# A change to a kernel

A Trainium2 kernel in Tile for eight cores. Each change is traced through the code before it is run; then its result is given, and at the end why.

## The inputs

From the reference program:

~~~python
D_MODEL = 1024
BATCH = 1
SEQ = 2048
DEPTH = 1
D_MIX = D_MODEL
HEAD_DIM = 64
ATTN_WIDTH = D_MIX // 2
ATTN_HEADS = ATTN_WIDTH // HEAD_DIM
CONV_DIM = D_MIX - ATTN_WIDTH
CONV_GROUPS = 8
CONV_K = 3
D_FF = 2816
BLOCK_Q = 128
EPS = 1e-6
N_MOD = 6
IN_SPLITS = (ATTN_WIDTH, 2 * ATTN_WIDTH, 3 * ATTN_WIDTH, 3 * ATTN_WIDTH + ATTN_HEADS,
             3 * ATTN_WIDTH + ATTN_HEADS + CONV_DIM, 3 * ATTN_WIDTH + ATTN_HEADS + 2 * CONV_DIM)
D_IN = 3 * ATTN_WIDTH + ATTN_HEADS + 3 * CONV_DIM
kernel_name = "hymba_fox_shortconv_convffn_adaln"
_drawn_inputs = setup_float32
def setup_float32(seed: int = 0) -> dict:
    key = jax.random.key(0)
    ks = jax.random.split(key, 16)
    f32 = jnp.float32
    nrm = lambda k, shape, std: jax.random.normal(k, shape, f32) * std
    return {
        "x": nrm(ks[0], (BATCH, SEQ, D_MODEL), 1.0),
        "c": nrm(ks[1], (BATCH, D_MODEL), 1.0),
        "w_ada": nrm(ks[2], (DEPTH, D_MODEL, N_MOD * D_MODEL), 0.5 * D_MODEL ** -0.5),
        "b_ada": nrm(ks[3], (DEPTH, N_MOD * D_MODEL), 0.02),
        "norm1_g": 1.0 + nrm(ks[4], (DEPTH, D_MODEL), 0.02),
        "w_in": nrm(ks[5], (DEPTH, D_MODEL, D_IN), D_MODEL ** -0.5),
        "b_forget": jax.random.uniform(ks[6], (DEPTH, ATTN_HEADS), f32, 1.0, 4.0),
        "q_norm_g": 1.0 + nrm(ks[7], (DEPTH, HEAD_DIM), 0.02),
        "k_norm_g": 1.0 + nrm(ks[8], (DEPTH, HEAD_DIM), 0.02),
        "conv_mix_w": nrm(ks[9], (DEPTH, CONV_K, CONV_DIM), CONV_K ** -0.5),
        "w_out": nrm(ks[10], (DEPTH, D_MIX, D_MODEL), D_MIX ** -0.5),
        "norm2_g": 1.0 + nrm(ks[11], (DEPTH, D_MODEL), 0.02),
        "w_up": nrm(ks[12], (DEPTH, D_MODEL, 2 * D_FF), D_MODEL ** -0.5),
        "ffn_conv_w": nrm(ks[13], (DEPTH, CONV_K, 2 * D_FF), CONV_K ** -0.5),
        "w_down": nrm(ks[14], (DEPTH, D_FF, D_MODEL), D_FF ** -0.5),
    }
def setup_float32(seed=0):
    import zlib
    import numpy as np
    out = dict(_drawn_inputs(seed))
    spreads = {}
    factors = {'norm1_g': 6.038,
     'q_norm_g': 200.0,
     'k_norm_g': 200.0,
     'norm2_g': 63.172,
     'b_forget': 57.136}
    for name, (base, spread) in spreads.items():
        noise = np.random.default_rng([zlib.crc32(name.encode()), seed]).standard_normal(out[name].shape)
        drawn = base * np.exp(spread * noise) if base else spread * noise
        out[name] = __import__('jax').numpy.asarray(drawn.astype(out[name].dtype))
    for name, factor in factors.items():
        out[name] = (out[name] * factor).astype(out[name].dtype)
    return out
def setup_inputs():
    return {k: jnp.asarray(v).astype(jnp.bfloat16) for k, v in setup_float32(0).items()}
~~~

## The kernel

This version passes the check below.

~~~python
import itertools
import numpy as np
import concourse.bass as bass
import concourse.tile as tile
from concourse import mybir
BF = mybir.dt.bfloat16
F32 = mybir.dt.float32
ACT = mybir.ActivationFunctionType
ALU = mybir.AluOpType
AX = mybir.AxisListType
GROUPS = [list(range(8))]
EPS = 1e-6
NEG = -1e30
NF = 22
NA = 4
def input_shard_spec():
    return {}
def kernel(tc, ins, outs):
    nc = tc.nc
    V, S, G, PE = nc.vector, nc.scalar, nc.gpsimd, nc.tensor
    pid = nc.partition_id()
    out = outs[0]
    x = ins["x"][0]
    w_in = ins["w_in"][0]
    w_up = ins["w_up"][0]
    w_down = ins["w_down"][0]
    w_out = ins["w_out"][0]
    S.preload_act_table_set("natural_log_exp_and_others")
    with (
        tc.sbuf_pool(name="wts", bufs=1) as wp,
        tc.sbuf_pool(name="keep", bufs=1) as kp,
        tc.psum_pool(name="ps", bufs=2) as pp,
    ):
        NB = [6, 6, 6, 4]
        RO = 73728
        R1 = RO + 16384
        wr = wp.tile([128, 8, 385], BF, name="wr", offset=RO)
        xt = [wp.tile([128, 1024], BF, name=f"xt{p}", offset=RO + 6176 + 2048 * p) for p in range(2)]
        xsend = [wp.tile([128, 4, 128], BF, name=f"xsend{p}", offset=RO + 10272 + 1024 * p) for p in range(4)]
        wada = [
            wp.tile([128, 8, 256], BF, name="wadaA", offset=R1 + 32768),
            wp.tile([128, 8, 512], BF, name="wadaB", offset=R1 + 32768 + 4096),
        ]
        XTh = [wp.tile([128, 8, 4, 128], BF, name=f"XT{p}", offset=R1 + 8192 * p) for p in range(4)]
        def XT(p, k, sl):
            return XTh[2 * p + k // 4][:, sl, k % 4, :]
        ident = kp.tile([128, 128], BF, name="ident")
        M1 = kp.tile([128, 512], F32, name="M1")
        M2 = kp.tile([128, 128], BF, name="M2")
        U = kp.tile([128, 128], F32, name="U")
        onesf = kp.tile([128, 128], F32, name="onesf")
        ones = kp.tile([128, 128], BF, name="ones")
        bones = kp.tile([128, 128], BF, name="bones")
        onesd = kp.tile([128, 128], BF, name="onesd")
        V.memset(ones[:], 1.0)
        V.memset(onesd[:], 1.0 / 1024)
        V.memset(onesf[:], 1.0)
        V.memset(bones[:], 0.0)
        V.memset(bones[0:64, 0:64], 1.0)
        V.memset(bones[64:128, 64:128], 1.0)
        G.affine_select(out=ident[:], in_=ones[:], pattern=[[-1, 128]], compare_op=ALU.is_equal, fill=0.0, base=0, channel_multiplier=1)
        V.memset(M1[:], 0.0)
        V.memset(M2[:], 0.0)
        G.affine_select(out=M2[:], in_=M2[:], pattern=[[1, 128]], compare_op=ALU.is_ge, fill=NEG, base=0, channel_multiplier=-1)
        G.affine_select(out=M1[:, 384:512], in_=M1[:, 384:512], pattern=[[-1, 128]], compare_op=ALU.is_ge, fill=NEG, base=0, channel_multiplier=1)
        G.affine_select(out=U[:], in_=onesf[:], pattern=[[1, 128]], compare_op=ALU.is_ge, fill=0.0, base=0, channel_multiplier=-1)
        mods1 = kp.tile([128, 8, 2], F32, name="mods1")
        mods2 = kp.tile([128, 8, 4], F32, name="mods2")
        m1f = mods1[:].rearrange("p r j -> p (r j)")
        m2f = mods2[:].rearrange("p r j -> p (r j)")
        xTr = [kp.tile([128, 8, 130], BF, name=f"xTr{p}") for p in range(2)]
        mixs = [kp.tile([128, 8, 130], BF, name=f"mixs{p}") for p in range(2)]
        mixr = [kp.tile([128, 8, 130], BF, name=f"mixr{p}") for p in range(2)]
        pvA = kp.tile([128, 22], F32, name="pvA")
        pvB = kp.tile([128, 14], F32, name="pvB")
        a1 = kp.tile([128, 8], F32, name="a1")
        a2 = kp.tile([128, 8], F32, name="a2")
        fcf = kp.tile([128, 3, 44], F32, name="fcf")
        epst = kp.tile([128, 1], F32, name="epst")
        V.memset(epst[:], EPS)
        with tc.sbuf_pool(name="ph1", bufs=1) as p1:
            SC = wp.tile([128, 10, 512], BF, name="SC", offset=49152)
            xh = SC[0:4, 8:10, :].rearrange("p a b -> p (a b)")
            xhat = [SC[:, 4 + 2 * p:6 + 2 * p, :].rearrange("p a b -> p (a b)") for p in range(2)]
            ws = p1.tile([128, 8, 385], BF, name="ws")
            prA = p1.tile([22, 128], BF, name="prA")
            prB = p1.tile([14, 128], BF, name="prB")
            V.memset(prB[:], 0.0)
            nc.scalar.dma_start(out=xt[1][:], in_=x[bass.ds(pid * 128 + 1024, 128), :])
            wa4 = ins["w_ada"][0].rearrange("(k p) f -> p k f", p=128)
            bada = ins["b_ada"][0]
            nc.sync.dma_start(out=xt[0][:], in_=x[bass.ds(pid * 128, 128), :])
            nc.sync.dma_start(out=wada[0][:], in_=wa4[:, :, bass.ds(pid * 256, 256)])
            nc.sync.dma_start(out=prA[0:8, :], in_=ins["c"][0].rearrange("(k p) -> k p", p=128))
            nc.sync.dma_start(out=prA[8:16, :], in_=ins["norm1_g"][0].rearrange("(k p) -> k p", p=128))
            nc.sync.dma_start(out=prA[16:18, :], in_=bada[bass.ds(pid * 256, 256)].rearrange("(j p) -> j p", p=128))
            nc.sync.dma_start(out=prA[18:22, :], in_=bada[bass.ds(pid * 512 + 2048, 512)].rearrange("(j p) -> j p", p=128))
            hmt = nc.inline_tensor(np.concatenate([np.zeros((1, 128)), np.ones((7, 128))]).astype(np.float32), name="hmt")
            hrow = p1.tile([1, 128], F32, name="hrow")
            G.dma_start(out=prB[9:10, 0:64], in_=ins["q_norm_g"][0:1, :])
            G.dma_start(out=prB[9:10, 64:128], in_=ins["k_norm_g"][0:1, :])
            G.dma_start(out=prB[8:9, 0:1], in_=ins["b_forget"][0:1, bass.ds(pid, 1)])
            G.dma_start(out=prB[10:13, 0:64], in_=ins["conv_mix_w"][0][:, bass.ds(pid * 64, 64)])
            G.dma_start(out=prB[0:8, :], in_=ins["norm2_g"][0].rearrange("(k p) -> k p", p=128))
            w3 = w_in.rearrange("(k p) f -> p k f", p=128)
            segs = [(0, 0, 64), (512, 64, 64), (2568, 128, 64), (1544, 192, 64), (1024, 256, 64), (2056, 320, 64)]
            for src, dst, n in segs[:4]:
                nc.sync.dma_start(out=wr[:, :, dst:dst + n], in_=w3[:, :, bass.ds(pid * 64 + src, n)])
            nc.sync.dma_start(out=wr[:, :, 384:385], in_=w3[:, :, bass.ds(pid + 1536, 1)])
            for src, dst, n in segs[4:]:
                nc.sync.dma_start(out=wr[:, :, dst:dst + n], in_=w3[:, :, bass.ds(pid * 64 + src, n)])
            ppa = pp.tile([128, 22], BF, name="ppa", tag="m", bufs=2)
            PE.transpose(ppa[:], prA[:], ident[0:22, 0:22])
            V.tensor_copy(pvA[:], ppa[:])
            ce = p1.tile([128, 8], F32, name="ce")
            cact = p1.tile([128, 8], BF, name="cact")
            S.activation(out=ce[:], in_=pvA[:, 0:8], func=ACT.Exp, scale=-1.0)
            V.tensor_scalar(out=ce[:], in0=ce[:], scalar1=1.0, scalar2=None, op0=ALU.add)
            V.reciprocal(ce[:], ce[:])
            V.tensor_tensor(out=cact[:], in0=ce[:], in1=pvA[:, 0:8], op=ALU.mult)
            def xprep(p):
                sqa = SC[:, 2 * p, :]
                sqb = SC[:, 2 * p + 1, :]
                ss = p1.tile([128, 2], F32, name="ss", bufs=2)
                S.activation(out=sqa, in_=xt[p][:, 0:512], func=ACT.Square, accum_out=ss[:, 0:1])
                V.tensor_tensor_reduce(
                    out=sqb, in0=xt[p][:, 512:1024], in1=xt[p][:, 512:1024], scale=1.0 / 1024, scalar=EPS,
                    op0=ALU.mult, op1=ALU.add, accum_out=ss[:, 1:2],
                )
                S.activation(out=ss[:, 0:1], in_=ss[:, 0:1], func=ACT.Ln, scale=1.0 / 1024, bias=ss[:, 1:2])
                S.activation(out=ss[:, 0:1], in_=ss[:, 0:1], func=ACT.Exp, scale=-0.5)
                for h in range(2):
                    V.tensor_scalar(out=xhat[p][:, 512 * h:512 * h + 512], in0=xt[p][:, 512 * h:512 * h + 512], scalar1=ss[:, 0:1], scalar2=None, op0=ALU.mult)
                    pt = pp.tile([128, 512], BF, name="pt", tag="s", bufs=3)
                    for k in range(4):
                        PE.transpose(pt[:, k * 128:k * 128 + 128], xhat[p][:, 512 * h + k * 128:512 * h + k * 128 + 128], ident[:])
                    xs2 = xsend[2 * p + h][:].rearrange("p k f -> p (k f)")
                    if h == 0:
                        S.activation(out=xs2, in_=pt[:], func=ACT.Copy)
                    else:
                        V.tensor_copy(xs2, pt[:])
            wub = [wp.tile([128, 8, 2, 768], BF, name=f"wub{b}", offset=24576 * b) for b in range(3)]
            wu4 = w_up.rearrange("(k p) (h f) -> p k h f", p=128, h=2)
            modl = [p1.tile([128, 2], F32, name="modl1"), p1.tile([128, 4], F32, name="modl2")]
            def ada(g, j0, n):
                pm = pp.tile([128, 512], F32, name="pm", tag="m", bufs=2)
                for j in range(n):
                    for k in range(8):
                        PE.matmul(pm[:, j:j + 1], wada[g][:, k, j * 128:j * 128 + 128], cact[:, k:k + 1], start=(k == 0), stop=(k == 7))
                V.tensor_tensor(out=modl[g][:], in0=pm[:, 0:n], in1=pvA[:, 16 + j0:16 + j0 + n], op=ALU.add)
            bias = p1.tile([128, 3], F32, name="bias")
            zb = p1.tile([128, 1], F32, name="zb")
            dg = p1.tile([64, 3, 64], BF, name="dg")
            gqf = p1.tile([128, 1], F32, name="gqf")
            sh1 = p1.tile([128, 8], BF, name="sh1")
            cc1 = tc.collective(
                replica_groups=GROUPS, shared_outs=[XTh[0][:], XTh[1][:], XTh[2][:], XTh[3][:], mods1[:], mods2[:]], sems=6
            )
            cc = cc1.__enter__()
            if True:
                def send(i, dst, src, pat):
                    return i, dst, cc.remote_dma_broadcast_einops(dst, src, remote_sem=cc.sems[i], repeat=pat)
                def land(h):
                    cc.wait_inc(cc.sems[h[0]], h[2], acquire=[h[1]])
                PX = "R p k f -> S p R k f"
                ada(0, 0, 2)
                h0 = send(0, mods1[:], modl[0][:], "R p j -> S p R j")
                xprep(0)
                h1 = send(1, XTh[0][:], xsend[0][:], PX)
                h2_ = send(2, XTh[1][:], xsend[1][:], PX)
                land(h0)
                V.scalar_tensor_tensor(out=a1[:], in0=m1f[:, 8:16], scalar=1.0, in1=pvA[:, 8:16], op0=ALU.add, op1=ALU.mult)
                V.tensor_copy(sh1[:], m1f[:, 0:8])
                for k in range(8):
                    if k % 2:
                        S.activation(out=ws[:, k], in_=wr[:, k], func=ACT.Copy, scale=a1[:, k:k + 1])
                    else:
                        V.tensor_scalar(out=ws[:, k], in0=wr[:, k], scalar1=a1[:, k:k + 1], scalar2=None, op0=ALU.mult)
                xprep(1)
                h3 = send(3, XTh[2][:], xsend[2][:], PX)
                h4 = send(4, XTh[3][:], xsend[3][:], PX)
                land(h1)
                for q in range(2):
                    G.tensor_copy(wada[1][0:1, 4 * q, 0:1], XTh[0][0:1, 0, 0, 0:1])
                    nc.sync.dma_start(out=wada[1][:, 4 * q:4 * q + 4], in_=wa4[:, 4 * q:4 * q + 4, bass.ds(pid * 512 + 2048, 512)])
                land(h2_)
                fcw = p1.tile([44, 3, 128], BF, name="fcw")
                G.tensor_copy(fcw[0:1, 0, 0:1], XTh[1][0:1, 0, 0, 0:1])
                nc.sync.dma_start(out=fcw[:], in_=ins["ffn_conv_w"][0].rearrange("t (j p) -> j t p", p=128))
                ppb = pp.tile([128, 14], BF, name="ppb", tag="m", bufs=2)
                PE.transpose(ppb[:], prB[:], ident[0:14, 0:14])
                V.tensor_copy(pvB[:, 0:13], ppb[:, 0:13])
                pb = pp.tile([128, 512], F32, name="pb", tag="m", bufs=2)
                for m in range(3):
                    for k in range(8):
                        PE.matmul(pb[:, m:m + 1], wr[:, k, m * 128:m * 128 + 128], sh1[:, k:k + 1], start=(k == 0), stop=(k == 7))
                for k in range(8):
                    PE.matmul(pb[0:1, 4:5], sh1[:, k:k + 1], wr[:, k, 384:385], start=(k == 0), stop=(k == 7))
                V.tensor_copy(bias[:], pb[:, 0:3])
                brow = p1.tile([1, 1], F32, name="brow")
                V.tensor_tensor(out=brow[:], in0=pb[0:1, 4:5], in1=pvB[0:1, 8:9], op=ALU.add)
                pb3 = pp.tile([128, 512], F32, name="pb3", tag="m", bufs=2)
                PE.matmul(pb3[:, 0:1], onesf[0:1, :], brow[:], start=True, stop=True)
                V.tensor_copy(zb[:], pb3[:, 0:1])
                for t in range(3):
                    V.tensor_scalar(out=dg[:, t], in0=ident[0:64, 0:64], scalar1=pvB[0:64, 10 + t:11 + t], scalar2=None, op0=ALU.mult)
                V.tensor_scalar(out=gqf[0:64], in0=pvB[0:64, 9:10], scalar1=0.125, scalar2=None, op0=ALU.mult)
                V.tensor_copy(gqf[64:128], pvB[64:128, 9:10])
                land(h3)
                land(h4)
                nc.sync.dma_start(out=hrow[:], in_=hmt[bass.ds(pid, 1), :])
                nc.sync.dma_start(out=xh[0:2, :], in_=x[bass.ds((pid * 128 + 2046) % 2048, 2), :])
                nc.sync.dma_start(out=xh[2:4, :], in_=x[bass.ds(pid * 128 + 1022, 2), :])
                for b in range(3):
                    for h in range(2):
                        for q in range(2):
                            G.tensor_copy(wub[b][0:1, 4 * q, h, 0:1], XTh[3][0:1, 0, 0, 0:1])
                            nc.sync.dma_start(out=wub[b][:, 4 * q:4 * q + 4, h], in_=wu4[:, 4 * q:4 * q + 4, h, 768 * b:768 * b + 768])
            def mods2_exchange():
                ada(1, 2, 4)
                land(send(5, mods2[:], modl[1][:], "R p j -> S p R j"))
                cc1.__exit__(None, None, None)
                V.scalar_tensor_tensor(out=a2[:], in0=m2f[:, 16:24], scalar=1.0, in1=pvB[:, 0:8], op0=ALU.add, op1=ALU.mult)
            def late_setup():
                phm = pp.tile([128, 512], F32, name="phm", tag="m", bufs=2)
                PE.matmul(phm[:, 0:1], hrow[:], onesf[0:1, 0:1], start=True, stop=True)
                V.tensor_copy(pvB[:, 13:14], phm[:, 0:1])
                pfc = pp.tile([128, 3, 44], BF, name="pfc", tag="m", bufs=2)
                for t in range(3):
                    PE.transpose(pfc[:, t, :], fcw[:, t, :], ident[0:44, 0:44])
                V.tensor_copy(fcf[:], pfc[:])
                for p in range(2):
                    ptr = pp.tile([128, 1024], BF, name="ptr", tag="m", bufs=2)
                    for k in range(8):
                        PE.transpose(ptr[:, k * 128:k * 128 + 128], xt[p][:, k * 128:k * 128 + 128], ident[:])
                    V.tensor_copy(xTr[p][:, :, 2:130], ptr[:].rearrange("p (k f) -> p k f", k=8))
                pth = pp.tile([128, 8, 4], BF, name="pth", tag="m", bufs=2)
                for k in range(8):
                    PE.transpose(pth[:, k, :], xh[:, k * 128:k * 128 + 128], ident[0:4, 0:4])
                for p in range(2):
                    V.tensor_copy(xTr[p][:, :, 0:2], pth[:, :, 2 * p:2 * p + 2])
                wout = wp.tile([128, 8, 1024], BF, name="wout", offset=RO)
                for half in range(2):
                    nc.sync.dma_start(
                        out=wout[64 * half:64 * half + 64],
                        in_=w_out[512 * half:512 * half + 512, :].rearrange("(r p) f -> p r f", p=64),
                    )
                return wout
            QA = p1.tile([128, 2048], BF, name="QA")
            KA = p1.tile([128, 2048], BF, name="KA")
            VB = p1.tile([128, 16, 132], BF, name="VB")
            PR = p1.tile([64, 2050], BF, name="PR")
            FG = p1.tile([128, 16], F32, name="FG")
            PF = p1.tile([128, 17], F32, name="PF")
            G.memset(QA[64:128, :], 0.0)
            G.memset(KA[64:128, :], 0.0)
            G.memset(KA[64:67, :], 1.0)
            G.memset(QA[96:99, :], 1.0)
            G.memset(VB[:, :, 64:66], 1.0)
            G.memset(PR[:, 0:2], 0.0)
            G.memset(PF[:, 0:1], 0.0)
            G.memset(mixs[0][:, 0, 0:2], 0.0)
            def split(src, n, name, terms):
                sp = p1.tile([128, n, terms], BF, name="sp" + name, bufs=4)
                V.tensor_copy(sp[:, :, 0], src)
                if terms == 2:
                    V.tensor_tensor(out=sp[:, :, 1], in0=src, in1=sp[:, :, 0], op=ALU.subtract)
                    return sp
                r = p1.tile([128, n], F32, name="r" + name, bufs=2)
                V.tensor_tensor(out=r[:], in0=src, in1=sp[:, :, 0], op=ALU.subtract)
                V.tensor_copy(sp[:, :, 1], r[:])
                V.tensor_tensor(out=sp[:, :, 2], in0=r[:], in1=sp[:, :, 1], op=ALU.subtract)
                return sp
            def rows(sp, n, terms, dst):
                pr = pp.tile([128, 512], F32, name="prow", tag="m", bufs=2)
                for t in range(n):
                    PE.matmul(pr[0:terms, t * 128:t * 128 + 128], sp[:, t, :], ident[:], start=True, stop=True)
                S.activation(out=dst, in_=pr[0:terms, 0:128 * n], func=ACT.Copy)
            def qk_mm(c, lo, hi, acc, ms=(0, 1)):
                p, s0 = c // 2, 4 * (c % 2)
                for m in ms:
                    for k in range(lo, hi):
                        PE.matmul(acc[m][:], ws[:, k, 128 * m:128 * m + 128], XT(p, k, slice(s0, s0 + 4)), start=(k == 0), stop=(k == 7))
            def qk_acc(tag, bufs):
                return [pp.tile([128, 512], F32, name=f"pq{m}", tag=tag, bufs=bufs) for m in range(2)]
            def pv_unit(c, t0):
                p, s0 = c // 2, 4 * (c % 2)
                i = 4 * c + t0
                pvg = pp.tile([128, 2, 129], F32, name="pvg", tag="a", bufs=2)
                for t in range(2):
                    for k in range(8):
                        PE.matmul(pvg[:, t, :], XT(p, k, s0 + t0 + t), ws[:, k, 256:385], start=(k == 0), stop=(k == 7))
                S.activation(
                    out=VB[:, i:i + 2, :].rearrange("p t (a b) -> p t a b", a=2)[:, :, :, 0:64],
                    in_=pvg[:, :, 0:128].rearrange("p t (a b) -> p t a b", a=2), func=ACT.Copy,
                )
                S.activation(out=FG[:, i:i + 2], in_=pvg[:, :, 128], func=ACT.Identity, bias=zb[:])
            def z_chain(c):
                z = FG[:, 4 * c:4 * c + 4]
                az = p1.tile([128, 4], F32, name="az", bufs=2)
                lf = p1.tile([128, 4], F32, name="lf", bufs=2)
                V.scalar_tensor_tensor(out=az[:], in0=z, scalar=-1.0, in1=z, op0=ALU.mult, op1=ALU.max)
                S.activation(out=az[:], in_=az[:], func=ACT.Exp, scale=-1.0)
                S.activation(out=az[:], in_=az[:], func=ACT.Ln, bias=1.0)
                V.scalar_tensor_tensor(out=lf[:], in0=z, scalar=0.0, in1=az[:], op0=ALU.min, op1=ALU.subtract)
                V.tensor_tensor_scan(out=PF[:, 4 * c + 1:4 * c + 5], data0=onesf[:, 0:4], data1=lf[:], initial=PF[:, 4 * c:4 * c + 1], op0=ALU.mult, op1=ALU.add)
                return lf
            def f_split(c, lf):
                pf = pp.tile([128, 512], F32, name="pf", tag="m", bufs=2)
                PE.matmul(pf[:, 0:4], U[:], lf[:], start=True, stop=False)
                PE.matmul(pf[:, 0:4], onesf[:], PF[:, 4 * c:4 * c + 4], start=False, stop=True)
                nfc = p1.tile([128, 4], F32, name="nfc", bufs=2)
                V.tensor_scalar(out=nfc[:], in0=pf[:, 0:4], scalar1=-1.0, scalar2=None, op0=ALU.mult)
                return split(nfc[:], 4, "f", 3)
            def f_rows(c, sp):
                rows(sp, 4, 3, KA[96:99, 512 * c:512 * c + 512])
            def qk_stat(c, pq):
                qs = p1.tile([128, 512], F32, name="qs", bufs=2)
                sq = p1.tile([128, 512], BF, name="qsq", bufs=2)
                S.activation(out=sq[:], in_=pq[:], func=ACT.Square, bias=bias[:, 0:1])
                S.activation(out=qs[:], in_=pq[:], func=ACT.Identity, bias=bias[:, 0:1])
                return qs, sq
            def qk_norm(c, qs, sq):
                cols = slice(512 * c, 512 * c + 512)
                pss = pp.tile([128, 512], F32, name="pss", tag="m", bufs=2)
                PE.matmul(pss[:], bones[:], sq[:], start=True, stop=True)
                rq = p1.tile([128, 512], F32, name="rq", bufs=2)
                S.activation(out=rq[:], in_=pss[:], func=ACT.Ln, scale=1.0 / 64, bias=epst[:])
                S.activation(out=rq[:], in_=rq[:], func=ACT.Exp, scale=-0.5)
                V.scalar_tensor_tensor(out=QA[0:64, cols], in0=qs[0:64], scalar=gqf[0:64], in1=rq[0:64], op0=ALU.mult, op1=ALU.mult)
                V.scalar_tensor_tensor(out=KA[0:64, cols], in0=qs[64:128], scalar=gqf[64:128], in1=rq[64:128], op0=ALU.mult, op1=ALU.mult)
            def cx_prod(c, pc):
                cgs = p1.tile([64, 512], BF, name="cgs", bufs=2)
                S.activation(out=cgs[:], in_=pc[0:64], func=ACT.Identity, bias=bias[0:64, 1:2])
                V.scalar_tensor_tensor(out=PR[:, 512 * c + 2:512 * c + 514], in0=pc[64:128], scalar=bias[64:128, 1:2], in1=cgs[:], op0=ALU.add, op1=ALU.mult)
            def conv_mix(c):
                p, s0 = c // 2, 4 * (c % 2)
                pbg = pp.tile([64, 512], BF, name="pbg", tag="m", bufs=2)
                for t in range(4):
                    PE.transpose(pbg[:, t * 128:t * 128 + 128], VB[:, 4 * c + t, 66:130], ident[:])
                bgs = p1.tile([64, 512], F32, name="bgs", bufs=1)
                S.activation(out=bgs[:], in_=pbg[:], func=ACT.Identity, bias=bias[64:128, 2:3])
                pt1 = pp.tile([64, 512], F32, name="pt1", tag="m", bufs=2)
                for t in range(3):
                    PE.matmul(pt1[:], dg[:, t], PR[:, 512 * c + t:512 * c + t + 512], start=(t == 0), stop=(t == 2))
                V.tensor_tensor(
                    out=mixs[p][64:128, s0:s0 + 4, 2:130],
                    in0=pt1[:].rearrange("p (t f) -> p t f", t=4),
                    in1=bgs[:].rearrange("p (t f) -> p t f", t=4),
                    op=ALU.mult,
                )
            def proj_units(c):
                pv_unit(c, 0)
                yield
                pv_unit(c, 2)
                lf = z_chain(c)
                yield
                acc = qk_acc("a", 2)
                qk_mm(c, 0, 8, acc, (0,))
                qs, sq = qk_stat(c, acc[0])
                yield
                sp = f_split(c, lf)
                qk_mm(c, 0, 8, acc, (1,))
                cx_prod(c, acc[1])
                qk_norm(c, qs, sq)
                yield
                f_rows(c, sp)
                conv_mix(c)
                yield
            PTs = {}
            def a1_(i):
                n = (i + 1) * 128
                nch = (n + 511) // 512
                mx = p1.tile([128, 4], F32, name="mx", bufs=4)
                nm = p1.tile([128, 1], F32, name="nm", bufs=4)
                scr = p1.tile([128, 512], BF, name="scr", bufs=1)
                for ch in range(nch):
                    w = min(512, n - 512 * ch)
                    last = ch == nch - 1
                    pS = pp.tile([128, 512], F32, name="pS", tag="s", bufs=3)
                    PE.matmul(pS[:, 0:w], QA[:, i * 128:i * 128 + 128], KA[:, 512 * ch:512 * ch + w], start=True, stop=True)
                    if last:
                        V.tensor_tensor_reduce(
                            out=scr[:, 0:w], in0=pS[:, 0:w], in1=M1[:, 512 - w:512], scale=1.0, scalar=3 * NEG,
                            op0=ALU.add, op1=ALU.max, accum_out=mx[:, ch:ch + 1],
                        )
                    else:
                        V.reduce_max(mx[:, ch:ch + 1], pS[:, 0:w], axis=AX.X)
                V.tensor_reduce(out=nm[:], in_=mx[:, 0:nch], axis=AX.X, op=ALU.max, negate=True)
                rows(split(nm[:], 1, "m", 2), 1, 2, QA[64:66, i * 128:i * 128 + 128])
            def a2_(i):
                PT = p1.tile([128, 16, 128], BF, name="PTt", bufs=3)
                PTs[i] = PT
                for j0 in range(0, i + 1, 4):
                    n = min(4, i + 1 - j0)
                    pT = pp.tile([128, 512], F32, name="pT", tag="s", bufs=3)
                    for jj in range(n):
                        j = j0 + jj
                        PE.matmul(pT[:, jj * 128:jj * 128 + 128], KA[:, j * 128:j * 128 + 128], QA[:, i * 128:i * 128 + 128], start=True, stop=(j < i))
                        if j == i:
                            PE.matmul(pT[:, jj * 128:jj * 128 + 128], ident[:], M2[:], start=False, stop=True)
                    S.activation(out=PT[:, j0:j0 + n, :], in_=pT[:, 0:128 * n].rearrange("p (a b) -> p a b", b=128), func=ACT.Exp)
            def a3_(i):
                p, s = i // 8, i % 8
                PT = PTs.pop(i)
                po = pp.tile([128, 65], F32, name="po", tag="o", bufs=1)
                for j in range(i + 1):
                    PE.matmul(po[:], PT[:, j], VB[:, j, 0:65], start=(j == 0), stop=(j == i))
                rc = p1.tile([128, 1], F32, name="rc", bufs=2)
                at = p1.tile([128, 64], BF, name="at", bufs=2)
                V.reciprocal(rc[:], po[:, 64:65])
                S.activation(out=at[:], in_=po[:, 0:64], func=ACT.Copy, scale=rc[:])
                pa = pp.tile([64, 128], BF, name="pa", tag="m", bufs=2)
                PE.transpose(pa[:], at[:], ident[:])
                S.activation(out=mixs[p][0:64, s, 2:130], in_=pa[:], func=ACT.Identity, bias=bias[0:64, 2:3])
                if i < 15:
                    i2 = i + 1
                    G.tensor_copy(mixs[i2 // 8][:, i2 % 8, 0:2], mixs[p][:, s, 128:130])
            def drain(gen, n):
                for _ in range(n):
                    if next(gen, "end") == "end":
                        return
            def exchange(p):
                with tc.collective(replica_groups=GROUPS, shared_outs=[mixr[p][:]], sems=1) as cc:
                    inc = cc.remote_dma_broadcast_einops(mixr[p][:], mixs[p][:], remote_sem=cc.sems[0], rearrange="R p S f -> S p R f")
                    cc.wait_inc(cc.sems[0], inc, acquire=[mixr[p][:]])
            acc0, acc1 = qk_acc("a", 2), qk_acc("s", 3)
            for h in range(2):
                qk_mm(0, 4 * h, 4 * h + 4, acc0)
                qk_mm(1, 4 * h, 4 * h + 4, acc1)
            st0 = qk_stat(0, acc0[0])
            cx_prod(0, acc0[1])
            st1 = qk_stat(1, acc1[0])
            cx_prod(1, acc1[1])
            qk_norm(0, *st0)
            qk_norm(1, *st1)
            lfs = []
            for c in range(2):
                pv_unit(c, 0)
                pv_unit(c, 2)
                lfs.append(z_chain(c))
            sps = [f_split(c, lfs[c]) for c in range(2)]
            for c in range(2):
                f_rows(c, sps[c])
            conv_mix(0)
            conv_mix(1)
            mods2_exchange()
            wd = [
                None,
                wp.tile([128, 8, 1024], BF, name="wd1", offset=R1 + 16384),
                wp.tile([128, 6, 1024], BF, name="wd2", offset=R1 + 32768),
            ]
            wd3 = w_down.rearrange("(j p) f -> p j f", p=128)
            def load_wd(b, gate):
                n = 8 if b < 2 else 6
                for h in range(2):
                    lo, hi = h * n // 2, (h + 1) * n // 2
                    nc.sync.dma_start(out=wd[b][0:1, lo, 0:1], in_=gate[0:1, 0, 0:1])
                    nc.sync.dma_start(out=wd[b][:, lo:hi], in_=wd3[:, 8 * b + lo:8 * b + hi])
            X1, H2 = [None, None], [None, None]
            GTs = [None, None]
            cnt = [0]
            p2s = []
            def etile(name, shape, dt, off):
                cnt[0] += 1
                return wp.tile(shape, dt, name=f"e{name}{cnt[0]}", offset=R1 + off)
            def mk(p, name, shape, dt, bufs, off, i=0):
                if p == 0 and (i < NA or name not in ("u0", "u1", "sg", "pr")):
                    return etile(name, shape, dt, off + (i % bufs) * ((shape[-1] * 4 + 31) // 32 * 32))
                return p2s[0].tile(shape, dt, name=name, bufs=bufs)
            def head_units(p):
                x1 = mk(p, "x1", [128, 8, 130], F32, 1, 0)
                h2 = mk(p, "h2", [128, 8, 130], BF, 1, 4160)
                GTs[p] = mk(p, "gt", [128, NF, 128], BF, 1, 6240)
                sq = mk(p, "sq2", [128, 8, 130], BF, 1, 11872)
                for m in range(8):
                    pw = pp.tile([128, 130], F32, name="pw", tag="a", bufs=2)
                    for r in range(8):
                        PE.matmul(pw[:], wout[:, r, m * 128:m * 128 + 128], mixr[p][:, r, :], start=(r == 0), stop=(r == 7))
                    V.scalar_tensor_tensor(out=x1[:, m], in0=pw[:], scalar=m2f[:, m:m + 1], in1=xTr[p][:, m], op0=ALU.mult, op1=ALU.add)
                    S.activation(out=sq[:, m], in_=x1[:, m], func=ACT.Square)
                    if m % 2:
                        yield
                pn = pp.tile([128, 130], F32, name="pn", tag="m", bufs=2)
                for m in range(8):
                    PE.matmul(pn[:], onesd[:], sq[:, m], start=(m == 0), stop=(m == 7))
                r2 = mk(p, "r2", [128, 130], F32, 1, 13952)
                S.activation(out=r2[:], in_=pn[:], func=ACT.Ln, bias=epst[:])
                S.activation(out=r2[:], in_=r2[:], func=ACT.Exp, scale=-0.5)
                for m in range(8):
                    th = mk(p, "th", [128, 130], F32, 3, 14496, m)
                    V.scalar_tensor_tensor(out=th[:], in0=x1[:, m], scalar=a2[:, m:m + 1], in1=r2[:], op0=ALU.mult, op1=ALU.mult)
                    S.activation(out=h2[:, m], in_=th[:], func=ACT.Identity, bias=m2f[:, 8 + m:9 + m])
                if p == 0:
                    V.tensor_scalar(out=h2[:, :, 0:2], in0=h2[:, :, 0:2], scalar1=pvB[:, 13:14], scalar2=None, op0=ALU.mult)
                X1[p], H2[p] = x1, h2
                yield
            def up(p, j):
                h2, gt = H2[p], GTs[p]
                us = []
                for half in range(2):
                    f = j + NF * half
                    tag = "a" if half or (p == 0 and j < NA) else "s"
                    pu = pp.tile([128, 130], F32, name="pu", tag=tag, bufs=3 if tag == "s" else 2)
                    for k in range(8):
                        PE.matmul(pu[:], wub[j // 6][:, k, half, (j % 6) * 128:(j % 6) * 128 + 128], h2[:, k, :], start=(k == 0), stop=(k == 7))
                    u = mk(p, f"u{half}", [128, 128], F32, 2 if p == 0 and j < NA else 3, 11872 + 1024 * half, j)
                    S.activation(out=u[:], in_=pu[:, 0:128], func=ACT.Copy, scale=fcf[:, 0, f:f + 1])
                    V.scalar_tensor_tensor(out=u[:], in0=pu[:, 1:129], scalar=fcf[:, 1, f:f + 1], in1=u[:], op0=ALU.mult, op1=ALU.add)
                    V.scalar_tensor_tensor(out=u[:], in0=pu[:, 2:130], scalar=fcf[:, 2, f:f + 1], in1=u[:], op0=ALU.mult, op1=ALU.add)
                    us.append(u)
                sg = mk(p, "sg", [128, 128], F32, 2, 11872 + 2048, j)
                if p == 0 and j < 13:
                    pr = mk(p, "pr", [128, 128], F32, 2, 11872 + 3072, j)
                    V.tensor_scalar(out=sg[:], in0=us[0][:], scalar1=-44.0, scalar2=None, op0=ALU.max)
                    S.activation(out=sg[:], in_=sg[:], func=ACT.Exp, scale=-1.0)
                    S.activation(out=sg[:], in_=sg[:], func=ACT.Ln, bias=1.0)
                    S.activation(out=sg[:], in_=sg[:], func=ACT.Exp, scale=-1.0)
                    G.tensor_tensor(out=pr[:], in0=us[0][:], in1=us[1][:], op=ALU.mult)
                    G.tensor_tensor(out=gt[:, j], in0=sg[:], in1=pr[:], op=ALU.mult)
                else:
                    S.activation(out=sg[:], in_=us[0][:], func=ACT.Silu)
                    G.tensor_tensor(out=gt[:, j], in0=sg[:], in1=us[1][:], op=ALU.mult)
            def fill0():
                yield from head_units(0)
                for j in range(NA):
                    up(0, j)
                    yield
            late = iter(())
            early = itertools.chain(proj_units(2), proj_units(3))
            for i in range(19):
                if i < 16:
                    a1_(i)
                if 0 <= i - 2 < 16:
                    a2_(i - 2)
                if 0 <= i - 3:
                    a3_(i - 3)
                if i < 10:
                    drain(early, 1)
                if i == 4:
                    wout = late_setup()
                if i == 10:
                    exchange(0)
                    load_wd(2, mixr[0])
                    load_wd(1, mixr[0])
                    late = fill0()
                if i >= 12:
                    drain(late, 1 if i < 16 else 2)
            exchange(1)
            drain(late, 99)
        with tc.sbuf_pool(name="ph2", bufs=1, reuse_waits="tile") as p2:
            p2s.append(p2)
            wub.append(p2.tile([128, 8, 2, 512], BF, name="wub3"))
            for h in range(2):
                nc.sync.dma_start(out=wub[3][0:1, 0, h, 0:1], in_=mixr[1][0:1, 0, 0:1])
                nc.sync.dma_start(out=wub[3][:, :, h], in_=wu4[:, :, h, 2304:2816])
            wd[0] = p2.tile([128, 8, 1024], BF, name="wd0")
            load_wd(0, mixr[1])
            for j in range(NA, 9):
                up(0, j)
            drain(head_units(1), 99)
            for p in range(2):
                for j in range(9 if p == 0 else 0, NF):
                    up(p, j)
                gt = GTs[p]
                x1 = X1[p]
                OR = wp.tile([128, 8, 1024], BF, name=f"OR{p}", offset=RO if p == 0 else 0)
                ccx = tc.collective(replica_groups=GROUPS, shared_outs=[OR[:]], sems=4 if p == 0 else 8, stream=f"o{p}")
                cc = ccx.__enter__()
                O = p2.tile([128, 1024], BF, name="O", bufs=2)
                for q in range(4):
                    hs = []
                    for m in (2 * q, 2 * q + 1):
                        py = pp.tile([128, 128], F32, name="py", tag="s", bufs=3)
                        for j in range(NF):
                            PE.matmul(py[:], wd[j // 8][:, j % 8, m * 128:m * 128 + 128], gt[:, j], start=(j == 0), stop=(j == NF - 1))
                        oT = p2.tile([128, 128], BF, name="oT", bufs=2)
                        V.scalar_tensor_tensor(out=oT[:], in0=py[:], scalar=m2f[:, 24 + m:25 + m], in1=x1[:, m, 2:130], op0=ALU.mult, op1=ALU.add)
                        pot = pp.tile([128, 128], BF, name="pot", tag="m", bufs=2)
                        PE.transpose(pot[:], oT[:], ident[:])
                        V.tensor_copy(O[:, m * 128:m * 128 + 128], pot[:])
                        if p == 1:
                            hs.append((m, 128 * m, 128))
                        elif m % 2:
                            hs.append((q, 256 * q, 256))
                        if hs and hs[-1][1] + hs[-1][2] == 128 * m + 128:
                            sl = slice(hs[-1][1], 128 * m + 128)
                            inc = cc.remote_dma_broadcast_einops(OR[:, :, sl], O[:, sl], remote_sem=cc.sems[hs[-1][0]], repeat="R p f -> S p R f")
                            hs[-1] = (hs[-1][0], sl, inc)
                    oc = OR[:, :, 256 * q:256 * q + 256]
                    for si, sl, inc in hs:
                        cc.wait_inc(cc.sems[si], inc, acquire=[OR[:, :, sl]])
                    nc.sync.dma_start(
                        out=out[0, 1024 * p:1024 * p + 1024, 256 * q:256 * q + 256].rearrange("(r t) f -> t r f", t=128),
                        in_=oc,
                    )
                ccx.__exit__(None, None, None)
~~~

## The check

Each version is built for the chip and then run in the instruction-level simulator with its race detector on. The run must end, and the outputs must be finite and agree with the reference within bounds. A version can fail by a data race, a semaphore race, a deadlock, NaN or inf, wrong values, a read of memory that it has not written, or a refusal by the build. The simulator fills memory that was never written with NaN and refuses most reads of bytes that still belong to an earlier tile. Tile gives a tile its slot at its first write; tiles of one tag take their slots in the order in which the code first writes them, while other ready work may be reordered; a deadlock over slots is found when the kernel is built.

## Change 1, to the kernel above

~~~diff
--- before.py
+++ after.py
@@ -12,7 +12,7 @@
 EPS = 1e-6
 NEG = -1e30
 NF = 22
-NA = 4
+NA = 8
 def input_shard_spec():
     return {}
 def kernel(tc, ins, outs):
@@ -86,15 +86,14 @@
             prA = p1.tile([22, 128], BF, name="prA")
             prB = p1.tile([14, 128], BF, name="prB")
             V.memset(prB[:], 0.0)
-            nc.scalar.dma_start(out=xt[1][:], in_=x[bass.ds(pid * 128 + 1024, 128), :])
             wa4 = ins["w_ada"][0].rearrange("(k p) f -> p k f", p=128)
             bada = ins["b_ada"][0]
+            nc.scalar.dma_start(out=prA[0:8, :], in_=ins["c"][0].rearrange("(k p) -> k p", p=128))
             nc.sync.dma_start(out=xt[0][:], in_=x[bass.ds(pid * 128, 128), :])
             nc.sync.dma_start(out=wada[0][:], in_=wa4[:, :, bass.ds(pid * 256, 256)])
-            nc.sync.dma_start(out=prA[0:8, :], in_=ins["c"][0].rearrange("(k p) -> k p", p=128))
-            nc.sync.dma_start(out=prA[8:16, :], in_=ins["norm1_g"][0].rearrange("(k p) -> k p", p=128))
-            nc.sync.dma_start(out=prA[16:18, :], in_=bada[bass.ds(pid * 256, 256)].rearrange("(j p) -> j p", p=128))
-            nc.sync.dma_start(out=prA[18:22, :], in_=bada[bass.ds(pid * 512 + 2048, 512)].rearrange("(j p) -> j p", p=128))
+            nc.scalar.dma_start(out=prA[8:16, :], in_=ins["norm1_g"][0].rearrange("(k p) -> k p", p=128))
+            nc.scalar.dma_start(out=prA[16:18, :], in_=bada[bass.ds(pid * 256, 256)].rearrange("(j p) -> j p", p=128))
+            nc.scalar.dma_start(out=prA[18:22, :], in_=bada[bass.ds(pid * 512 + 2048, 512)].rearrange("(j p) -> j p", p=128))
             hmt = nc.inline_tensor(np.concatenate([np.zeros((1, 128)), np.ones((7, 128))]).astype(np.float32), name="hmt")
             hrow = p1.tile([1, 128], F32, name="hrow")
             G.dma_start(out=prB[9:10, 0:64], in_=ins["q_norm_g"][0:1, :])
@@ -106,9 +105,13 @@
             segs = [(0, 0, 64), (512, 64, 64), (2568, 128, 64), (1544, 192, 64), (1024, 256, 64), (2056, 320, 64)]
             for src, dst, n in segs[:4]:
                 nc.sync.dma_start(out=wr[:, :, dst:dst + n], in_=w3[:, :, bass.ds(pid * 64 + src, n)])
-            nc.sync.dma_start(out=wr[:, :, 384:385], in_=w3[:, :, bass.ds(pid + 1536, 1)])
-            for src, dst, n in segs[4:]:
-                nc.sync.dma_start(out=wr[:, :, dst:dst + n], in_=w3[:, :, bass.ds(pid * 64 + src, n)])
+            def load_rest():
+                V.tensor_copy(xt[1][0:1, 0:1], xsend[1][0:1, 0, 0:1])
+                nc.sync.dma_start(out=xt[1][:], in_=x[bass.ds(pid * 128 + 1024, 128), :])
+                V.tensor_copy(wr[0:1, 0, 256:385:128], xsend[1][0:1, 0, 0:2])
+                for src, dst, n in segs[4:]:
+                    nc.sync.dma_start(out=wr[:, :, dst:dst + n], in_=w3[:, :, bass.ds(pid * 64 + src, n)])
+                nc.sync.dma_start(out=wr[:, :, 384:385], in_=w3[:, :, bass.ds(pid + 1536, 1)])
             ppa = pp.tile([128, 22], BF, name="ppa", tag="m", bufs=2)
             PE.transpose(ppa[:], prA[:], ident[0:22, 0:22])
             V.tensor_copy(pvA[:], ppa[:])
@@ -167,15 +170,18 @@
                 h0 = send(0, mods1[:], modl[0][:], "R p j -> S p R j")
                 xprep(0)
                 h1 = send(1, XTh[0][:], xsend[0][:], PX)
+                load_rest()
                 h2_ = send(2, XTh[1][:], xsend[1][:], PX)
                 land(h0)
                 V.scalar_tensor_tensor(out=a1[:], in0=m1f[:, 8:16], scalar=1.0, in1=pvA[:, 8:16], op0=ALU.add, op1=ALU.mult)
                 V.tensor_copy(sh1[:], m1f[:, 0:8])
-                for k in range(8):
-                    if k % 2:
-                        S.activation(out=ws[:, k], in_=wr[:, k], func=ACT.Copy, scale=a1[:, k:k + 1])
-                    else:
-                        V.tensor_scalar(out=ws[:, k], in0=wr[:, k], scalar1=a1[:, k:k + 1], scalar2=None, op0=ALU.mult)
+                def scale_w(lo, hi):
+                    for k in range(8):
+                        if k % 2:
+                            S.activation(out=ws[:, k, lo:hi], in_=wr[:, k, lo:hi], func=ACT.Copy, scale=a1[:, k:k + 1])
+                        else:
+                            V.tensor_scalar(out=ws[:, k, lo:hi], in0=wr[:, k, lo:hi], scalar1=a1[:, k:k + 1], scalar2=None, op0=ALU.mult)
+                scale_w(0, 256)
                 xprep(1)
                 h3 = send(3, XTh[2][:], xsend[2][:], PX)
                 h4 = send(4, XTh[3][:], xsend[3][:], PX)
@@ -191,19 +197,10 @@
                 PE.transpose(ppb[:], prB[:], ident[0:14, 0:14])
                 V.tensor_copy(pvB[:, 0:13], ppb[:, 0:13])
                 pb = pp.tile([128, 512], F32, name="pb", tag="m", bufs=2)
-                for m in range(3):
+                for m in range(2):
                     for k in range(8):
                         PE.matmul(pb[:, m:m + 1], wr[:, k, m * 128:m * 128 + 128], sh1[:, k:k + 1], start=(k == 0), stop=(k == 7))
-                for k in range(8):
-                    PE.matmul(pb[0:1, 4:5], sh1[:, k:k + 1], wr[:, k, 384:385], start=(k == 0), stop=(k == 7))
-                V.tensor_copy(bias[:], pb[:, 0:3])
-                brow = p1.tile([1, 1], F32, name="brow")
-                V.tensor_tensor(out=brow[:], in0=pb[0:1, 4:5], in1=pvB[0:1, 8:9], op=ALU.add)
-                pb3 = pp.tile([128, 512], F32, name="pb3", tag="m", bufs=2)
-                PE.matmul(pb3[:, 0:1], onesf[0:1, :], brow[:], start=True, stop=True)
-                V.tensor_copy(zb[:], pb3[:, 0:1])
-                for t in range(3):
-                    V.tensor_scalar(out=dg[:, t], in0=ident[0:64, 0:64], scalar1=pvB[0:64, 10 + t:11 + t], scalar2=None, op0=ALU.mult)
+                V.tensor_copy(bias[:, 0:2], pb[:, 0:2])
                 V.tensor_scalar(out=gqf[0:64], in0=pvB[0:64, 9:10], scalar1=0.125, scalar2=None, op0=ALU.mult)
                 V.tensor_copy(gqf[64:128], pvB[64:128, 9:10])
                 land(h3)
@@ -221,6 +218,21 @@
                 land(send(5, mods2[:], modl[1][:], "R p j -> S p R j"))
                 cc1.__exit__(None, None, None)
                 V.scalar_tensor_tensor(out=a2[:], in0=m2f[:, 16:24], scalar=1.0, in1=pvB[:, 0:8], op0=ALU.add, op1=ALU.mult)
+            def vb_setup():
+                scale_w(256, 385)
+                pbv = pp.tile([128, 512], F32, name="pbv", tag="m", bufs=2)
+                for k in range(8):
+                    PE.matmul(pbv[:, 0:1], wr[:, k, 256:384], sh1[:, k:k + 1], start=(k == 0), stop=(k == 7))
+                for k in range(8):
+                    PE.matmul(pbv[0:1, 4:5], sh1[:, k:k + 1], wr[:, k, 384:385], start=(k == 0), stop=(k == 7))
+                V.tensor_copy(bias[:, 2:3], pbv[:, 0:1])
+                brow = p1.tile([1, 1], F32, name="brow")
+                V.tensor_tensor(out=brow[:], in0=pbv[0:1, 4:5], in1=pvB[0:1, 8:9], op=ALU.add)
+                pb3 = pp.tile([128, 512], F32, name="pb3", tag="m", bufs=2)
+                PE.matmul(pb3[:, 0:1], onesf[0:1, :], brow[:], start=True, stop=True)
+                V.tensor_copy(zb[:], pb3[:, 0:1])
+                for t in range(3):
+                    V.tensor_scalar(out=dg[:, t], in0=ident[0:64, 0:64], scalar1=pvB[0:64, 10 + t:11 + t], scalar2=None, op0=ALU.mult)
             def late_setup():
                 phm = pp.tile([128, 512], F32, name="phm", tag="m", bufs=2)
                 PE.matmul(phm[:, 0:1], hrow[:], onesf[0:1, 0:1], start=True, stop=True)
@@ -428,6 +440,7 @@
             for h in range(2):
                 qk_mm(0, 4 * h, 4 * h + 4, acc0)
                 qk_mm(1, 4 * h, 4 * h + 4, acc1)
+            vb_setup()
             st0 = qk_stat(0, acc0[0])
             cx_prod(0, acc0[1])
             st1 = qk_stat(1, acc1[0])
@@ -465,7 +478,7 @@
                 cnt[0] += 1
                 return wp.tile(shape, dt, name=f"e{name}{cnt[0]}", offset=R1 + off)
             def mk(p, name, shape, dt, bufs, off, i=0):
-                if p == 0 and (i < NA or name not in ("u0", "u1", "sg", "pr")):
+                if p == 0 and (i < NA or name not in ("u0", "u1", "v", "sg", "pr")):
                     return etile(name, shape, dt, off + (i % bufs) * ((shape[-1] * 4 + 31) // 32 * 32))
                 return p2s[0].tile(shape, dt, name=name, bufs=bufs)
             def head_units(p):
@@ -488,7 +501,7 @@
                 S.activation(out=r2[:], in_=pn[:], func=ACT.Ln, bias=epst[:])
                 S.activation(out=r2[:], in_=r2[:], func=ACT.Exp, scale=-0.5)
                 for m in range(8):
-                    th = mk(p, "th", [128, 130], F32, 3, 14496, m)
+                    th = mk(p, "th", [128, 130], F32, 3 if p == 0 else 2, 14496, m)
                     V.scalar_tensor_tensor(out=th[:], in0=x1[:, m], scalar=a2[:, m:m + 1], in1=r2[:], op0=ALU.mult, op1=ALU.mult)
                     S.activation(out=h2[:, m], in_=th[:], func=ACT.Identity, bias=m2f[:, 8 + m:9 + m])
                 if p == 0:
@@ -500,17 +513,24 @@
                 us = []
                 for half in range(2):
                     f = j + NF * half
-                    tag = "a" if half or (p == 0 and j < NA) else "s"
+                    tag = "a" if half or (p == 0 and j < 5) else "s"
                     pu = pp.tile([128, 130], F32, name="pu", tag=tag, bufs=3 if tag == "s" else 2)
                     for k in range(8):
                         PE.matmul(pu[:], wub[j // 6][:, k, half, (j % 6) * 128:(j % 6) * 128 + 128], h2[:, k, :], start=(k == 0), stop=(k == 7))
+                    pre = p == 0 and j < 10
                     u = mk(p, f"u{half}", [128, 128], F32, 2 if p == 0 and j < NA else 3, 11872 + 1024 * half, j)
                     S.activation(out=u[:], in_=pu[:, 0:128], func=ACT.Copy, scale=fcf[:, 0, f:f + 1])
-                    V.scalar_tensor_tensor(out=u[:], in0=pu[:, 1:129], scalar=fcf[:, 1, f:f + 1], in1=u[:], op0=ALU.mult, op1=ALU.add)
-                    V.scalar_tensor_tensor(out=u[:], in0=pu[:, 2:130], scalar=fcf[:, 2, f:f + 1], in1=u[:], op0=ALU.mult, op1=ALU.add)
+                    if half == 0 and not pre:
+                        v = mk(p, "v", [128, 128], F32, 3, 0)
+                        S.activation(out=v[:], in_=pu[:, 1:129], func=ACT.Copy, scale=fcf[:, 1, f:f + 1])
+                        V.scalar_tensor_tensor(out=u[:], in0=pu[:, 2:130], scalar=fcf[:, 2, f:f + 1], in1=u[:], op0=ALU.mult, op1=ALU.add)
+                        G.tensor_tensor(out=u[:], in0=u[:], in1=v[:], op=ALU.add)
+                    else:
+                        V.scalar_tensor_tensor(out=u[:], in0=pu[:, 1:129], scalar=fcf[:, 1, f:f + 1], in1=u[:], op0=ALU.mult, op1=ALU.add)
+                        V.scalar_tensor_tensor(out=u[:], in0=pu[:, 2:130], scalar=fcf[:, 2, f:f + 1], in1=u[:], op0=ALU.mult, op1=ALU.add)
                     us.append(u)
                 sg = mk(p, "sg", [128, 128], F32, 2, 11872 + 2048, j)
-                if p == 0 and j < 13:
+                if p == 0 and j < 10:
                     pr = mk(p, "pr", [128, 128], F32, 2, 11872 + 3072, j)
                     V.tensor_scalar(out=sg[:], in0=us[0][:], scalar1=-44.0, scalar2=None, op0=ALU.max)
                     S.activation(out=sg[:], in_=sg[:], func=ACT.Exp, scale=-1.0)
~~~

### Trace

1. Hunks in order.
 - `NA` goes from 4 to 8. This affects `mk`, `up`, `fill0` and the phase-2 loop over `range(NA, 9)`.
 - The four `prA` loads move to the scalar queue, and the early `xt[1]` load goes.
 - `load_rest` holds `xt[1]`, `wr` columns 256:384 and column 384, with one small copy from `xsend[1]` written before the `xt[1]` load and one before the `wr` loads.
 - `load_rest()` is called after send 1. `scale_w(lo, hi)` splits the scaling, and only 0:256 is done there.
 - `pb` keeps m = 0, 1. The third bias column, `brow`, `zb` and `dg` leave the collective.
 - `vb_setup` holds those on PSUM tag "m" (`pbv`, `pb3`) and is called after the first `qk_mm` loops.
 - `mk` names "v" in its tuple. `th` has 2 buffers for p = 1.
 - `up`: PSUM tag threshold becomes j < 5, a new tile `v` appears, a GpSimd add is introduced, and the `pr` branch now covers j < 10.

2. The `prA` loads. The four DMAs write rows 0:8, 8:16, 16:18 and 18:22, all 22 rows, before `PE.transpose(ppa[:], prA[:], ...)`. Tile generates the semaphores, and plain copies on the scalar queue are legal. Closed by the row ranges.

3. `load_rest`. Is anything read before it is written? `xsend[1]` is written in `xprep(0)` at h = 1, which is traced before the call. `xt[1][0:1, 0:1]` is a bf16 first write, and the DMA over it is an ordinary write after write. `wr[0:1, 0, 256:385:128]` names columns 256 and 384, two elements, against `xsend[1][0:1, 0, 0:2]`, also two. `segs[4:]` fill 256:320 and 320:384, and the last DMA fills 384. `xprep(1)`, the first reader of `xt[1]`, comes later. All columns have a writer.

4. `scale_w`. `qk_mm` reads `ws[:, k, 128*m:128*m+128]` with m ≤ 1, so columns 0:256, which `scale_w(0, 256)` writes. `pv_unit` reads `ws[:, k, 256:385]`, and its first call follows `vb_setup()`, which runs `scale_w(256, 385)`. On `wr`, the later `wout` at offset RO comes in `late_setup`, after these readers. Closed.

5. `vb_setup` values. `bias[:, 2:3]` is first read in `conv_mix(0)`, `zb` in `pv_unit`, and `dg` in `conv_mix`; all follow the call. `st0 = qk_stat(...)` uses `bias[:, 0:1]`, and `cx_prod` uses `bias[:, 1:2]`, both written by `V.tensor_copy(bias[:, 0:2], pb[:, 0:2])`. In `pbv`, group column 0 finishes before column 4 starts its own group. The second `start` clears bits over the bank, as the Trainium skill's PSUM page says, but not the data, and column 0 needs no further add. `pvB[0:1, 8:9]` was copied from `ppb` earlier. Tag "m" has two slots; `pbv` is released after the `brow` add and `pb3` after `zb`. The accumulators held meanwhile are on tags "a" and "s". Closed.

6. Early tiles with `NA = 8`. `u0` sits at R1 + 11872 and + 12384, `u1` at + 12896 and + 13408, `sg` at + 13920 and + 14432, `pr` at + 14944 and + 15456, ending at 15968. This is below 16384, where `wd1` begins. `sq2`, `r2` and `th` share bytes there, but their last reads precede `up(0, 0)`. j = 6, 7 use `wub[1]`, loaded. `fill0` yields 5 + 8 times; i = 12..15 drain 4, i = 16..18 drain 6, and the rest go in `drain(late, 99)`. In the j = 5..7 trips, half 0 uses tag "s", which is read at once by ScalarE and VectorE and freed. Closed.

7. Space in phase 2, in bytes. `wp` reaches R1 + 32768 + 12288 = 135168. `kp`: 4352 for masks and constants, 192 for mods, 12480 for `xTr`, `mixs`, `mixr`, 800 for the small ones, making 17824. `p2`: `wub3` 16384, `wd0` 16384, `x1` 4160, `h2` 2080, `gt` 5632, `sq2` 2080, `r2` 544, `th` 1088, `u0` and `u1` 3072, `v` 1536, `sg` 1024, `pr` 1024, `O` 4096, `oT` 512, making 59616. The total is 212608 against about 212,800 (SBUF page: about 208 KiB usable). It fits with about 200 to spare on this count, a thin margin.

8. The new add. `G.tensor_tensor(out=u[:], in0=u[:], in1=v[:], ...)` touches SBUF only, fp32. `v` is written by ScalarE from `pu[:, 1:129]`, and no PSUM operand reaches GpSimd. Legal.

9. Where does `v` live? `v = mk(p, "v", [128, 128], F32, 3, 0)` passes off = 0 and leaves `i` at its default 0. For p = 1, `mk` falls to `p2s[0].tile`, three buffers. For p = 0 the test is `p == 0 and (i < NA or name not in (...))`. With i = 0 and NA = 8, `i < NA` is true, so the name in the tuple is never consulted, and the result is `etile("v", ..., 0 + 0)`. That is a `wp` tile at R1 + 0, 512 bytes per partition.

10. Who else has R1 + 0? `x1 = mk(p, "x1", [128, 8, 130], F32, 1, 0)` for p = 0 is an `etile` at R1 + 0, 4160 bytes. Is `x1` dead by then? `pre = p == 0 and j < 10`, so the first p = 0 `v` comes at `up(0, 10)`, in the final loop over j = 9..21. After that loop stands `x1 = X1[p]`, and each m does `V.scalar_tensor_tensor(out=oT[:], in0=py[:], ..., in1=x1[:, m, 2:130], ...)`. So `x1` is alive, and at m = 0 its read covers bytes 8 to 520, which `v` overlaps.

11. Which outcome follows? `v` gets its bytes at its first write, which must wait until the earlier owner `x1` is released; the release depends on all accessors of `x1`. The last of them is the `oT` instruction, which needs `py`. `py` accumulates over all 22 j and reads `gt[:, 10]`. `gt[:, 10]` needs `sg` and `us`, where `us[0]` comes from the add that reads `v`. So `v` waits for `x1`, `x1` waits for its `oT` reads, and those wait for `v`. No reordering breaks this, since every link is a data or slot dependence.

12. For j = 11..21 the later `v` tiles only queue behind the first one. p = 1 has no such overlap: its `x1` and `v` are separate `p2` tiles.

13. Weighing. Loads, scaling, bias and PSUM tags close. The space margin of about 200 bytes is thin but positive. The certain fault is `v` for p = 0 at the address of the living `x1`, a cycle over a slot present on every schedule, which should be found when the kernel is built. A read of overwritten `x1` bytes would be the alternative if the slot were handed over regardless, but slots are given only after release. The forecast is a deadlock.

Verdict before the run: it deadlocks (chance of passing: 4 in 100).

### Result

The version deadlocked.

~~~text
concourse.bass_interp.DeadlockException: Deadlock detected!
Tile ev46_2346 (needed by I-2347, InstActivation from kernel.py::525) is waiting for a slot of tag 'offset=90112 bytes=512 bufs=1 align_bytes=32' of pool 'wts' (bufs=1); live tiles on the bytes of that tag's free slots: ex11_1402.
Tile pu_2428 (needed by I-2429, InstMatmult from kernel.py::519) is waiting for a slot of tag 's' of pool 'ps' (bufs=3); all of that tag's slots are held by pu_2335, pu_2366, pu_2397.
Tile u1_2452 (needed by I-2453, InstActivation from kernel.py::522) is waiting for a slot of tag 'u1' (without tag= or offset=, a tile's tag is its name) of pool 'ph2' (bufs=3); all of that tag's slots are held by u1_2359, u1_2390, u1_2421.
Tile pu_2505 (needed by I-2506, InstMatmult from kernel.py::519) is waiting for a slot of tag 'a' of pool 'ps' (bufs=2); all of that tag's slots are held by pu_2443, pu_2474.
If the tiles on a line above must be live at the same time, raise bufs= for their tag or give some of them another tag.
If tiles on the same bytes must be live at the same time, give one of them other bytes, for example with offset= or a larger ring window.
Core 0, ins I-2348, InstTensorScalarPtr from kernel.py::526 deadlocked waiting for instruction I-2347, InstActivation from kernel.py::525 to complete in instruction I-2348
Core 0, ins I-2349, InstTensorTensor from kernel.py::527 deadlocked waiting for instruction I-2348, InstTensorScalarPtr from kernel.py::526 to complete in instruction I-2349
Core 0, ins I-2349, InstTensorTensor from kernel.py::527 deadlocked waiting for instruction I-2347, InstActivation from kernel.py::525 to complete in instruction I-2349
Core 0, ins I-2364, InstActivation from kernel.py::542 deadlocked waiting for instruction I-2349, InstTensorTensor from kernel.py::527 to complete in instruction I-2364
[cut]
~~~

## Trying a fix

Steps 9 to 11 found it: `ev46_2346` is the `v` of `up(0, 10)`, offset=90112 is R1 + 0, and `ex11_1402` is the living `x1`. The `pu` and `u1` lines queue behind it. The call for `v` must pass `j`, as those for `sg` and `pr` do.

~~~diff
--- before.py
+++ after.py
@@ -522,5 +522,5 @@
                     S.activation(out=u[:], in_=pu[:, 0:128], func=ACT.Copy, scale=fcf[:, 0, f:f + 1])
                     if half == 0 and not pre:
-                        v = mk(p, "v", [128, 128], F32, 3, 0)
+                        v = mk(p, "v", [128, 128], F32, 3, 0, j)
                         S.activation(out=v[:], in_=pu[:, 1:129], func=ACT.Copy, scale=fcf[:, 1, f:f + 1])
                         V.scalar_tensor_tensor(out=u[:], in0=pu[:, 2:130], scalar=fcf[:, 2, f:f + 1], in1=u[:], op0=ALU.mult, op1=ALU.add)
~~~

For p = 0 the tile `v` first appears at j = 10, so `i < NA` is false, the name is in the tuple, and `v` takes one of three `ph2` buffers that p = 1 already needs. The total stays at 212608 of about 212,800 bytes. Each `v` is freed by its GpSimd add, which waits for nothing of `x1`. What remains is a fault the deadlock hid, perhaps in the early tiles or the late loads; none shows in the code. Chance of passing: 90 in 100.

The patched version passed the check.

The run confirms that passing `j` cures the fault: `x1` and `v` no longer share bytes. It ran only in the simulator, not on a chip. The patch writes no wait and gives up no part of the change. "must pass `j`" is too strong: `p2s[0].tile` called directly in that branch would also do. "waits for nothing of `x1`" is loose too: the add needs earlier reads of `x1`, through `h2`, but not its release.

## Why change 1 failed

Deciding rule: a tile gets its slot only when the live tiles on those bytes are released, which the message shows; which bytes it wants comes from `mk` in the code. Before the change no `v` existed, and each call for a name in the tuple passed `j`, so a tile of the later iterations never landed among the early ones. The calls that kept the default made `x1`, `h2`, `gt`, `sq2` and `r2` in `head_units`, which belong there for p = 0.

On a chip. The build stops while the instructions are being ordered, so no program exists and nothing reaches a chip.

The trace in hindsight. The forecast was right, by the real cause. Steps 9 to 11 decided it, and they hold. Step 1 is wrong in saying that the third bias column, `brow`, `zb` and `dg` leave the collective: `vb_setup()` is called before `mods2_exchange()`, which is where `cc1.__exit__` stands, so they only leave the `if True:` block. The outcome does not turn on this. Recounting step 7 gives 135168 + 17824 + 59616 = 212608, so about 200 bytes below about 212,800. That doubt is settled by the patched version, which fits with the same `ph2` tiles, because `v` was already there with three buffers for p = 1. Its pass also supports the closings in steps 2 to 6 and 8 in the simulator, though no run tested those hunks alone.

To carry over. When a new tile goes through a helper that chooses its memory by an index argument with a default, evaluate the helper's condition with the default. Then check which tile living at the resulting address still has readers that depend on the new one.
